# A change to a kernel

A Trainium2 kernel in Tile for eight cores. Each change is traced through the code before it is run; then its result is given, and at the end why.

## The inputs

From the reference program:

~~~python
D_MODEL = 1024
BATCH = 1
SEQ = 512
DEPTH = 1
HEAD_DIM = 64
NSA_HEADS = 8
NSA_KV_GROUPS = 2
NSA_GROUP = NSA_HEADS // NSA_KV_GROUPS
NSA_WIDTH = NSA_HEADS * HEAD_DIM
NSA_KV_WIDTH = NSA_KV_GROUPS * HEAD_DIM
CMP_BLOCK = 32
CMP_STRIDE = 16
CMP_SPAN = CMP_BLOCK // CMP_STRIDE
CMP_HIDDEN = 256
SLC_BLOCK = 64
SLC_RATIO = SLC_BLOCK // CMP_STRIDE
SLC_TOPK = 16
OVERLAP_W = (1, 2, 2, 2, 1)
WINDOW = 512
WIN_QBLOCK = 128
REL_BUCKETS = 32
REL_MAX_DIST = 128
RWKV_HEADS = 8
RWKV_WIDTH = RWKV_HEADS * HEAD_DIM
LORA_W = 64
LORA_A = 64
LORA_G = 128
GN_EPS = 64e-5
D_FF = 2816
CONV_WIDTH = 3
RMS_EPS = 1e-6
NEG_INF = -1e30
FORCE = 1e9
RWKV_SIZES = (RWKV_WIDTH, RWKV_WIDTH, RWKV_WIDTH, LORA_W, LORA_A, LORA_G)
RWKV_IN_WIDTH = sum(RWKV_SIZES)
RWKV_SPLITS = tuple(np.cumsum(RWKV_SIZES)[:-1].tolist())
IN_WIDTH = sum(IN_SIZES)
IN_SPLITS = tuple(np.cumsum(IN_SIZES)[:-1].tolist())
kernel_name = 'hybrid_nsa_rwkv7_convffn'
~~~

The reference program's inputs, by name, type and shape, before any split over the cores:

~~~text
x: bfloat16 [1, 512, 1024]
attn_norm_g: bfloat16 [1, 1024]
w_in: bfloat16 [1, 1024, 5144]
rel_bias: bfloat16 [32, 8]
q_norm_g: bfloat16 [1, 64]
k_norm_g: bfloat16 [1, 64]
cmp_pe_k: bfloat16 [1, 32, 64]
cmp_w1_k: bfloat16 [1, 2048, 256]
cmp_w2_k: bfloat16 [1, 256, 64]
cmp_pe_v: bfloat16 [1, 32, 64]
cmp_w1_v: bfloat16 [1, 2048, 256]
cmp_w2_v: bfloat16 [1, 256, 64]
rwkv_mu: bfloat16 [1, 1792]
rwkv_w0: bfloat16 [1, 512]
rwkv_w2: bfloat16 [1, 64, 512]
rwkv_a0: bfloat16 [1, 512]
rwkv_a2: bfloat16 [1, 64, 512]
rwkv_g2: bfloat16 [1, 128, 512]
rwkv_k_k: bfloat16 [1, 512]
rwkv_k_a: bfloat16 [1, 512]
rwkv_r_k: bfloat16 [1, 8, 64]
rwkv_ln_g: bfloat16 [1, 512]
rwkv_ln_b: bfloat16 [1, 512]
w_proj_a: bfloat16 [1, 512, 1024]
w_proj_b: bfloat16 [1, 512, 1024]
w_out: bfloat16 [1, 1024, 1024]
ffn_norm_g: bfloat16 [1, 1024]
w_up: bfloat16 [1, 1024, 5632]
conv_w: bfloat16 [1, 3, 5632]
conv_b: bfloat16 [1, 5632]
w_down: bfloat16 [1, 2816, 1024]
~~~

## The kernel

This version passes the check below. Parts that the changes do not touch are left out, as marked.

~~~python
import contextlib
import math
import ml_dtypes
import numpy as np
import concourse.bass as bass
from concourse import mybir
BF = mybir.dt.bfloat16
F32 = mybir.dt.float32
AF = mybir.ActivationFunctionType
ALU = mybir.AluOpType
AX = mybir.AxisListType
GROUPS = [list(range(8))]
# ... lines 13 to 34 left out
def _constants():
# ... lines 36 to 53 left out
    offs, cols, n = {}, [], 0
# ... lines 55 to 69 left out
def kernel(tc, ins, outs):
# ... lines 71 to 76 left out
    with contextlib.ExitStack() as stack:
# ... lines 78 to 81 left out
        def S(shape, dt, name):
            return note((wp if name in KEEP else sp).tile(shape, dt, name=name))
        W_ = S
        def B2(name):
            t = note(sp.tile([128, 1024], BF, tag="b2", name=name, bufs=7))
            rings.setdefault("sb_b2", []).append(t[:].tensor.name)
# ... lines 88 to 94 stand in the diff
        HOLD = 0.2
        SPACE = {}
        ENG = {"pe": 0, "dve": 1, "act": 2, "pool": 3, "sp": 4}
# ... lines 98 to 101 left out
        streams = []
        def is_ap(v):
            return hasattr(v, "ap") and hasattr(v, "tensor")
        def region(ap):
# ... lines 106 to 108 left out
            if whole:
                return nm, slice(0, 4), None, 0, 1
            if SPACE[nm] == 1:
                return nm, slice(0, 4), None, 0, 1
            step = SPACE[nm]
            pat = [list(q) for q in ap.ap]
            p0, f0 = divmod(ap.offset, step)
# ... lines 116 to 121 left out
        def note(tile, psum=False):
            n = 1
            for d in tile.shape[1:]:
# ... lines 125 to 133 left out
        def ncols(ap):
            n = 1
            for s in ap.shape[1:]:
                n *= s
            return n
        def psum_of(*aps):
            return any(SPACE.get(a.tensor.name) == 1 for a in aps)
        def cost_of(eng, outs, ins_):
# ... lines 142 to 148 stand in the diff
                if psum_of(o, *ins_):
                    return 0.13 + 0.00096 * n
                if o.dtype == F32 or any(i.dtype == F32 and ncols(i) > 8 for i in ins_):
# ... lines 152 to 158 left out
        def lazy(eng, fn, cost=None, nout=1):
            def f(*a, **k):
                r = Rec()
                r.eng, r.fn, r.a, r.k, r.mark = ENG[eng], fn, a, k, None
                allp = [v for v in list(a) + [v for q, v in k.items() if q not in ("accum_out", "out")] if is_ap(v)]
                outs = ([k["out"]] if "out" in k else []) + allp[:nout if "out" not in k else 0]
                ins_ = allp[nout if "out" not in k else 0:]
                if fn is ttr:
                    outs.append(ins_.pop())
# ... lines 168 to 189 left out
        mm, act, stt = lazy("pe", e_mm), lazy("act", e_act), lazy("dve", e_stt)
        tt, ts, vcopy, ptt = lazy("dve", e_tt), lazy("dve", e_ts), lazy("dve", e_vcopy), lazy("pool", e_ptt)
        tr = lazy("pe", e_tr)
# ... lines 193 to 201 left out
        def rpow(t, np_, nf):
            return pow_(t, mhalf[0:np_, 0:nf])
# ... lines 204 to 206 left out
        def AL(tag, shape, dt=F32):
            r = Alloc(tag, BUFS[tag], lambda: PS(tag, shape, dt), True)
            r.shape, r.dt = shape, dt
            return r
        def TL(shape, dt, name, tag, bufs):
            return Alloc("sb_" + tag, bufs, lambda: sp.tile(shape, dt, tag=tag, name=name, bufs=bufs), False)
        class Wait:
            def __init__(self, *m):
                self.m = m
        class Mark:
            def __init__(self, m):
                self.m = m
# ... lines 219 to 387 left out
        with tc.manual_schedule(engines={E_.SP, E_.PE, E_.DVE, E_.Activation, E_.Pool}):
# ... lines 389 to 396 left out
            ident = C("ident")
# ... lines 398 to 405 left out
            xr = []
# ... lines 407 to 417 left out
            hT = W_([128, 8, 514], BF, "hT")
# ... lines 419 to 457 left out
            gB = W_([128, 2, 64], BF, "gB")
            for j, nm in enumerate(("k_norm_g", "q_norm_g")):
                ld(out=gB[:, j, :], in_=ins[nm][0:1, :].to_broadcast([128, 64]))
            Wkcv = B2("Wkcv")[:].rearrange("p (k j c) -> p k j c", k=8, j=2)
            for j, base in enumerate((512, 640)):
                ld(out=Wkcv[:, :, j, :], in_=wv[:, :, bass.ds(grp + base, 64)])
            RT2 = W_([40, 128], BF, "RT2")
# ... lines 465 to 467 left out
            cw1 = []
            cw2 = []
            for nm in ("k", "v"):
                t = note(sp.tile([128, 16, 256], BF, tag="cw1", name=f"cw1{nm}", bufs=2))
# ... lines 472 to 503 left out
            one1 = W_([128, 1], F32, "one1")
# ... lines 505 to 507 left out
            kcs = []
            for j in range(2):
                kc = S([128, 544], BF, f"kc{j}")
                nc.gpsimd.memset(kc[:, 511:544], 0.0)
                kcs.append(kc)
            zrw = S([1, 64], BF, "zrw")
            vms(zrw[:], 0.0)
            pwz = note(PS("rc", [128, 512]), True)
            rings.setdefault("rc", []).append(pwz[:].tensor.name)
# ... lines 517 to 520 left out
            eng_free[ENG["pool"]] = 12.8
            eng_free[ENG["dve"]] = 10.8
            gcol = W_([128, 8], F32, "gcol")
# ... lines 524 to 541 stand in the diff
                        pt = yield AL(tag, [128, 4, 128])
                        for k in range(4):
                            kk_ = 4 * hh + k
                            yield mm(pt[:, k, :], lhsT=xr[i][:, kk_ * 128:kk_ * 128 + 128], rhs=dgx[:], start=True, stop=True)
                        if hh == 0:
                            yield tt(hT[:, 0:4, dst], pt[:], gcol[:, 0:4].unsqueeze(2).to_broadcast([128, 4, 128]), op=ALU.mult)
                        else:
                            yield ts(hT[:, 4, dst], pt[:, 0, :], gcol[:, 4:5], None, op0=ALU.mult)
                            for k in range(1, 4):
                                yield act(hT[:, 4 + k, dst], pt[:, k, :], AF.Copy, scale=gcol[:, 4 + k:5 + k])
                    yield Mark(f"h{i}")
            c3 = W_([128, 10], F32, "c3")
            mu2 = W_([128, 2], F32, "mu2")
            om2 = W_([128, 2], F32, "om2")
            om3 = W_([128, 3], F32, "om3")
            hwa = W_([128, 2], F32, "hwa")
            ka2 = W_([128, 2], F32, "ka2")
            rkb = W_([128, 128], BF, "rkb")
            relB = W_([33, 128], BF, "relB")
            identf = W_([128, 128], F32, "identf")
            def columns():
                pg = yield AL("n", [128, 8], BF)
                yield tr(pg[:], RTa[:], ident[0:8, 0:8])
                yield vcopy(gcol[:], pg[:])
                yield Mark("gcol")
                pm_ = yield AL("n", [128, 2], BF)
                yield tr(pm_[:], RTm[:], ident[0:2, 0:2])
# ... lines 569 to 574 stand in the diff
                yield vcopy(c3[:], p3[:])
                yield ts(om3[:], c3[:, 7:10], -1.0, 1.0, op0=ALU.mult, op1=ALU.add)
                yield ts(hwa[:], c3[:, 0:2], 0.5, None, op0=ALU.mult)
                yield ts(ka2[:, 0:1], c3[:, 3:4], 0.5, None, op0=ALU.mult)
                yield ts(ka2[:, 1:2], c3[:, 3:4], -0.5, 1.0, op0=ALU.mult, op1=ALU.add)
                yield Mark("cols")
                yield vcopy(relB[:], rel[:].to_broadcast([33, 128]))
                yield Mark("relB")
                yield pcopy(identf[:], ident)
                yield ts(rkb[:], C("onesb"), c3[:, 6:7], None, op0=ALU.mult)
                yield Mark("rkb")
            oT = W_([128, 512], BF, "oT")
            gm = S([128, 512], BF, "gm")
            sgab = W_([128, 8, 2, 64], BF, "sgab")
            ga = W_([128, 8, 2, 64], BF, "ga")
            oR = W_([128, 8, 64], BF, "oR")
            g32 = W_([128, 8], F32, "g32")
            BIG = 3.0e38
            def exchange(dst, src, how, pat):
                def go():
                    with tc.collective(replica_groups=GROUPS, shared_outs=[dst], sems=1) as cc_:
                        (s_,) = cc_.sems
                        inc = cc_.remote_dma_broadcast_einops(dst, src, remote_sem=s_, **{how: pat})
                        cc_.wait_inc(s_, inc, acquire=[dst])
                return custom("pool", go, [dst], [src], 1.6, 0.2)
            xl0 = S([128, 512], BF, "xl0")
            xl1 = S([128, 512], BF, "xl1")
            v3 = lambda t: t[:].rearrange("p (c f) -> p c f", c=2)
            bc2 = lambda ap: ap.unsqueeze(1).to_broadcast([128, 2, 128])
# ... lines 604 to 606 left out
            kp = S([128, 256], BF, "kp")
            rkv = [S([128, 256], BF, f"rkv{j}") for j in range(3)]
            r_, k_, v_ = rkv
# ... lines 610 to 613 left out
            RH = S([128, 4, 128], BF, "RH")
            bl = S([128, 512], BF, "bl")
# ... lines 616 to 621 stand in the diff
                        yield Wait(*(("h0", "h1", "mu2") if hf == 0 else ("h2", "h3")))
                    h0 = hf * 256
                    pl = yield AL(tags[hf], [128, 258])
                    a = 1 if hf == 0 else 0
                    n = 256 if hf == 0 else 257
                    for k in range(8):
                        yield mm(pl[:, 0:n], lhsT=Wl[:, k, j * 128:(j + 1) * 128],
                                 rhs=hT[:, k, 257 + h0 - n:257 + h0], start=k == 0, stop=k == 7)
                    o = n - 256
                    yield act(dst[:, h0:h0 + 256], pl[:, o:o + 256], AF.Identity, scale=om2[:, j:j + 1])
                    yield stt(dst[:, h0 + a:h0 + 256], pl[:, 0:256 - a], mu2[:, j:j + 1], dst[:, h0 + a:h0 + 256],
                              op0=ALU.mult, op1=ALU.add)
            def proj(j, tag):
                p = yield AL(tag, [128, 258])
                for k in range(8):
                    for hf in range(2):
                        yield mm(p[hf * 64:hf * 64 + 64, 0:257], lhsT=Wrkv[:, j, k, :],
                                 rhs=hT[:, k, hf * 256:hf * 256 + 257], start=k == 0, stop=k == 7)
                t = rkv[j]
                yield act(t[:], p[:, 1:257], AF.Identity, scale=om3[:, j:j + 1])
                yield stt(t[:], p[:, 0:256], c3[:, 7 + j:8 + j], t[:], op0=ALU.mult, op1=ALU.add)
# ... lines 643 to 645 left out
            def chain():
                yield from lora(0, xl0, ("ra", "rb"), True)
                tw = bl[0:64, :]
# ... lines 649 to 670 stand in the diff
                    yield mm(pss[:, cc, :], lhsT=ksq[:, cc * 128:cc * 128 + 128], rhs=C("hsel"), start=True, stop=True)
                sse = S([128, 4], F32, "sse")
                yield ts(sse[:], pss[:].rearrange("p a b -> p (a b)"), 1e-24, None, op0=ALU.max)
                yield rpow(sse[:], 128, 4)
                yield scan(cs[:, 1:257], thw[:], one1[:].to_broadcast([128, 256]), 0.0, op0=ALU.add, op1=ALU.add)
                bp = S([128, 4], F32, "bp")
                mids = cs[:, 64:256:128]
                yield ts(bp[:, 0:2], mids, KAPPA, None, op0=ALU.mult)
                yield ts(bp[:, 2:4], mids, -KAPPA, None, op0=ALU.mult)
                Ef = S([128, 2, 130], BF, "Ef")
                Ei = S([128, 2, 128], BF, "Ei")
                for cc in range(2):
                    o = 128 * cc
# ... lines 684 to 702 stand in the diff
                for hf in range(2):
                    R = slice(hf * 64, hf * 64 + 64)
                    H = slice(2 * hf, 2 * hf + 2)
                    pb = yield AL("ra", [128, 2, 128])
                    pbt = yield AL("rb", [128, 2, 128])
                    for cc in range(2):
                        yield mm(pb[:, cc, :], lhsT=AR[R, cc, 0, :], rhs=Bt[R, cc, :], start=True, stop=True)
                    for cc in range(2):
                        yield mm(pbt[:, cc, :], lhsT=Bt[R, cc, :], rhs=AR[R, cc, 0, :], start=True, stop=True)
                    yield act(LabS[:, H, :], pb[:], AF.Copy)
                    yield tt(X[:, H], pbt[:], bc2(C("up1")), op=ALU.mult)
                    yield tt(X[:, H], X[:, H], bc2(ident), op=ALU.add)
                    yield tt(NL[2][:, H], LabS[:, H], bc2(C("lo2")), op=ALU.mult)
# ... lines 716 to 728 stand in the diff
            def inverse(hf, tag):
                H = slice(2 * hf, 2 * hf + 2)
                yield Wait(f"lab{hf}")
                yield tt(NL[4][:, H], LabS[:, H], bc2(C("lo4")), op=ALU.mult)
                for b in (8, 16, 32, 64):
                    yield ptt(NL[b][:, H], LabS[:, H], bc2(C(f"lo{b}")), op=ALU.mult)
                for b in (2, 4, 8, 16, 32, 64):
# ... lines 736 to 740 left out
                    yield act(half_view(Wf[b][:, H], b, 1), pw[:, 0].rearrange("p c (n b) -> p c n b", b=b), AF.Copy)
# ... lines 742 to 756 left out
            def side():
# ... lines 758 to 765 left out
                def gram(c):
                    hf, cc = divmod(c, 2)
                    R = slice(hf * 64, hf * 64 + 64)
# ... lines 769 to 781 left out
                plv = yield AL("rc", [128, 4, 64])
                for c in range(4):
                    yield mm(plv[:, c, :], lhsT=Gm[:, c, 128:256], rhs=tk(3, c), start=True, stop=True)
                yield act(RH[:, :, 64:128], plv[:], AF.Copy)
                yield Mark("rh")
                yield tt(dl[:, 0:1], cs[:, 192:193], cs[:, 64:65], op=ALU.subtract)
                yield tt(dl[0:64, 1:2], cs[0:64, 256:257], cs[0:64, 192:193], op=ALU.subtract)
                yield vcopy(dl[64:128, 1:2], dl[0:64, 1:2])
                yield tt(dl[64:128, 2:3], dl[64:128, 1:2], cs[64:128, 64:65], op=ALU.add)
                yield act(Dc[:, 0:1], dl[:, 0:1], AF.Exp, scale=-KAPPA)
                yield act(Dc[64:128, 2:3], dl[64:128, 2:3], AF.Exp, scale=-KAPPA)
                yield Mark("dc")
                yield Prio(0.15)
                rk = yield TL([128, 256], BF, "rk", "t05s", 1)
                yield tt(rk[:], r_[:], kp[:], op=ALU.mult)
                pbn = yield AL("rc", [128, 256])
                yield mm(pbn[:], lhsT=rkb[:], rhs=rk[:], start=True, stop=True)
                yield tt(rk[:], pbn[:], v_[:], op=ALU.mult)
# ... lines 800 to 819 stand in the diff
            def finish():
                TA = S([128, 4, 128], BF, "TA")
                PM = S([128, 64], BF, "PM")
                Us = {}
                yield Wait("rh", "dc")
                for hf in range(2):
                    yield Wait(f"inv{hf}")
                    ptv = yield AL(("ra", "rb")[hf], [128, 2, 128])
# ... lines 828 to 830 left out
                    if hf == 0:
                        yield vcopy(TA[:, 0:2], ptv[:])
                    else:
                        yield act(TA[:, 2:4], ptv[:], AF.Copy)
                def pm(c):
                    R = slice((c // 2) * 64, (c // 2) * 64 + 64)
                    pP = yield AL("ra", [128, 64])
                    yield mm(pP[R, :], lhsT=TA[:, c, 0:64], rhs=tk(1, c), start=True, stop=True)
                    yield tt(PM[R, :], pP[R, :], ident[R, R], op=ALU.add)
# ... lines 840 to 863 left out
                yield tt(Y2[0:64, 1, :], py2[0:64, 1, :], AR[0:64, 1, 1, :], op=ALU.add)
                yield tt(Y2[64:128], py2[64:128], AR[64:128, :, 1, :], op=ALU.add)
                yns, pys, mvs = [], [], []
                for hf in range(2):
                    R = slice(hf * 64, hf * 64 + 64)
                    py = yield AL(("ra", "rb")[hf], [128, 2, 64])
                    for cc in range(2):
# ... lines 871 to 873 left out
                        if c > 0:
                            yield mm(py[:, cc, :], lhsT=Y2[R, cc, :], rhs=Us[c][R, :], start=False, stop=True)
# ... lines 876 to 879 left out
                        yield bna(mv[:, cc, :], st[:, cc, :])
                    vre = S([128, 2], F32, f"vre{hf}")
# ... lines 882 to 888 stand in the diff
                    for cc in range(2):
                        yield ts(yn[:, cc, :], py[:, cc, :], mv[:, cc, 0:1], vre[:, cc:cc + 1],
                                 op0=ALU.subtract, op1=ALU.mult)
                    pyt = yield AL(("ra", "rb")[hf], [128, 256], BF)
# ... lines 893 to 899 stand in the diff
                yield exchange(oR[64:128], oT[64:128, :].rearrange("p (s f) -> p s f", s=8), "rearrange", A2A)
                yield Prio(0.2)
                yield Wait("cmp", "ga")
                w_ = yield TL([128, 16, 256], BF, "ws", "cw1", 2)
                ws[0] = w_
                mgb_ = w_[:].rearrange("p a b -> p (a b)")[:, 0:512].rearrange("p (c t) -> p c t", c=8)
                for h in range(2):
                    pzb = yield AL("rc", [128, 4, 64])
                    for c in range(4):
                        cc = 4 * h + c
                        for r in range(8):
                            yield mm(pzb[:, c, :], lhsT=Wab[64:128, r, cc * 128:cc * 128 + 128], rhs=oR[64:128, r, :],
# ... lines 912 to 917 stand in the diff
                kn = S([128, 512], BF, "kn")
                qT = S([128, 512], BF, "qT")
                nrs = {}
                yield Wait("relB")
                rvB = yield TL([128, 1024], BF, "rvB", "b2", 7)
                for i in range(2):
                    prv = yield AL("n", [128, 512])
                    yield mm(prv[:], lhsT=relB[:], rhs=oh[0:33, i * 512:(i + 1) * 512], start=True, stop=True)
                    yield act(rvB[:, i * 512:(i + 1) * 512], prv[:], AF.Copy)
                strip = S([128, 896], BF, "strip")
                base = skew_d[0:1, 127:1023]
                sk = bass.AP(base.tensor, base.offset, [[1023, 128], [1, 896]])
# ... lines 930 to 935 stand in the diff
                    for k in range(8):
                        yield mm(pn[:, 0:323], lhsT=hT[:, k, 1 + 128 * i:129 + 128 * i], rhs=Wn[:, k, 0:323],
                                 start=k == 0, stop=k == 7)
                    sq = yield TL([128, 3, 64], F32, "nsq", "nsq", 1)
                    yield act(sq[:].rearrange("p a b -> p (a b)"), pn[:, 0:192], AF.Square)
                    se = yield TL([128, 3], F32, "nse", "nse", 2)
                    yield rsum(se[:], sq[:], axis=AX.X)
                    yield ts(se[:], se[:], 64e-6, None, op0=ALU.add)
                    yield rpow(se[:], 128, 3)
                    yield act(Vt[:, i, :], pn[:, 192:320], AF.Copy)
                    yield act(gts[:, i, :], pn[:, 320:323], AF.Tanh, scale=0.5)
                    nr = yield TL([128, 3, 64], BF, "nnr", "nnr", 2)
                    for j in range(3):
                        yield stt(nr[:, j, :], pn[:, 64 * j:64 * j + 64], se[:, j:j + 1], gB[:, j // 2, :],
                                  op0=ALU.mult, op1=ALU.mult)
                    nrs[i] = nr
                def flip(i):
                    qs = slice(i * 128, i * 128 + 128)
                    nr = nrs[i]
                    pt = yield AL("n", [128, 2, 128], BF)
                    yield tr(pt[:, 0, :], nr[:, 0:2, :].rearrange("p a b -> p (a b)"), ident)
                    for j in range(2):
                        yield tr(pt[64 * j:64 * j + 64, 1, :], nr[:, 2, :], ident)
                    yield act(kn[:, qs], pt[:, 0, :], AF.Copy)
                    yield vcopy(qT[:, qs], pt[:, 1, :])
                yield from project(0)
                yield from project(1)
                yield from flip(0)
                yield from project(2)
# ... lines 965 to 990 stand in the diff
                mx = S([128, 4, 3], F32, "mx")
                sm = S([128, 4, 3], F32, "sm")
                Pts, PTs = {}, {}
                def score(i, j):
                    n = 128 * (i + 1)
                    m0 = (3 - i) * 128
                    R = slice(j * 64, j * 64 + 64)
                    psc = yield AL("n", [128, 512])
                    yield mm(psc[:, 0:n], lhsT=qT[R, i * 128:i * 128 + 128], rhs=kn[R, 0:n], start=True, stop=True)
                    z = yield TL([128, 512], F32, "z", "b2", 7)
                    m_ = mx[:, i, 1 + j:2 + j]
                    s_ = sm[:, i, 1 + j:2 + j]
                    yield ttred(z[:, 0:n], psc[:, 0:n], strip[:, m0:512], -1.0, BIG, ALU.add, ALU.min, m_)
                    P = yield TL([128, 512], BF, "P", "P", 3)
                    yield act(P[:, 0:n], z[:, 0:n], AF.Exp, scale=-1.0, bias=m_, accum_out=s_)
                    Pts[i, j] = P
                def flip_p(i, j):
# ... lines 1008 to 1011 left out
                    dg = yield TL([128, 128], BF, "dg", "dg", 3)
                    yield ts(dg[:], ident, s_, gts[:, i, 1 + j:2 + j], op0=ALU.mult, op1=ALU.mult)
# ... lines 1014 to 1017 left out
                    PT = yield TL([128, 512], BF, "PT", "PT", 3)
                    if j == 0:
                        yield act(PT[:, 0:n], ppt[:, 0:n], AF.Copy)
# ... lines 1021 to 1085 stand in the diff
                Pc = S([128, 4, 31], BF, "Pc")
                for i in range(4):
                    m0 = (3 - i) * 128
                    zc = yield TL([128, 31], F32, "zc", "zc", 2)
                    yield ttred(
                        zc[:], pcs[:, i, 0:31], strip[:, m0 + 31:m0 + 31 + 481:16], -1.0, BIG, ALU.add, ALU.min,
                        mx[:, i, 0:1])
                    yield act(Pc[:, i, :], zc[:], AF.Exp, scale=-1.0, bias=mx[:, i, 0:1], accum_out=sm[:, i, 0:1])
# ... lines 1094 to 1098 left out
                for i in range(4):
                    dg = yield TL([128, 128], BF, "dg", "dg", 3)
                    yield ts(dg[:], ident, sm[:, i, 0:1], gts[:, i, 0:1], op0=ALU.mult, op1=ALU.mult)
                    yield mm(ppc[:, i * 128:i * 128 + 128], lhsT=Pc[:, i, :], rhs=dg[:], start=True, stop=True)
                PTc = S([31, 512], BF, "PTc")
                yield act(PTc[:], ppc[:], AF.Copy)
                yield from flip_p(0, 0)
                yield from flip_p(0, 1)
                yield from pv(0)
# ... lines 1108 to 1113 stand in the diff
                Stream(x_tiles("rb", (1, 3)), 0.0, 24),
                Stream(chain(), 0.0, 24),
# ... lines 1116 to 1123 stand in the diff
            def wsl(n):
                return ws[:, 512 * n:512 * n + 512].rearrange("p (c t) -> p c t", c=8)
            mgb = wsl(0)
# ... lines 1127 to 1130 left out
        pzas = [PS("n", [128, 4, 64]), PS("n", [128, 4, 64])]
        for h in range(2):
            H = slice(4 * h, 4 * h + 4)
# ... lines 1134 to 1139 left out
            e_tt(mer[:, H], mgb[:, H], mg0[:, H], op=ALU.add)
        px2 = [PS("ra", [128, 4, 64]), PS("rb", [128, 4, 64])]
# ... lines 1142 to 1145 left out
        for h in range(2):
            for c in range(8):
                o_ = px2[c // 4][:, c % 4, :]
                if h == 0:
                    e_mm(o_, lhsT=xown[:, c * 128:c * 128 + 128], rhs=ident[0:64, 0:64], start=False, stop=False)
# ... lines 1151 to 1153 left out
        pn2 = PS("rc", [64, 1])
        for h in range(2):
            H = slice(4 * h, 4 * h + 4)
            e_act(sq2[:, H], px2[h][:], AF.Square)
            e_tt(x2g[:, H], px2[h][:], g32[:, H].unsqueeze(2).to_broadcast([128, 4, 64]), op=ALU.mult)
            for k in range(4 * h, 4 * h + 4):
                e_mm(pn2[:], lhsT=sq2[:, k, :], rhs=C("one"), start=k == 0, stop=k == 7)
        n2 = S([64, 1], F32, "n2")
        e_ts(n2[:], pn2[:], 1024e-6, None, op0=ALU.add)
# ... lines 1163 to 1169 stand in the diff
        hall = [S([128, 8, 256], BF, f"hall{h}") for h in range(2)]
        aR = [S([128, 8, 64], BF, f"aR{j}") for j in range(3)]
        yall = S([128, 8, 512], BF, "yall")
        csz = (128, 128, 96)
        h2 = [S([128, 4, 64], BF, f"h2{h}") for h in range(2)]
# ... lines 1175 to 1178 left out
        ) as cc_:
            for h in range(2):
                e_tt(h2[h][:], x2g[:, 4 * h:4 * h + 4], n2r[:].unsqueeze(1).to_broadcast([128, 4, 64]), op=ALU.mult)
                inc = cc_.remote_dma_broadcast_einops(
                    hall[h][:], h2[h][:].rearrange("p k t -> p (k t)"), remote_sem=cc_.sems[h],
                    repeat="R P F -> S P R F")
# ... lines 1185 to 1190 left out
            for hh in range(2):
                R = slice(hh * 64, hh * 64 + 64)
                e_mm(dps[R, :], lhsT=ident[0:64, 0:64], rhs=xown[:, hh * 512:hh * 512 + 512], start=True, stop=False)
            for k in range(8):
                for hh in range(2):
                    R = slice(hh * 64, hh * 64 + 64)
                    e_mm(dps[R, :], lhsT=mer[:, k, :], rhs=Wo[:, k, hh * 512:hh * 512 + 512], start=False, stop=False)
            cw = S([128, 3, 8], F32, "cw")
            for j in range(3):
                cs_ = csz[j]
                pcw = PS("n", [128, 8], BF)
                e_tr(pcw[0:cs_, :], RT4[:, j * 128:j * 128 + cs_], ident[0:8, 0:8])
# ... lines 1203 to 1208 left out
                for k in ks:
                    e_mm(pu_[0:cs_, :], lhsT=Wup[:, v, k, j * 128:j * 128 + cs_],
                       rhs=hall[k // 4][:, :, (k % 4) * 64:(k % 4) * 64 + 64], start=k == 0, stop=k == 7)
# ... lines 1212 to 1218 stand in the diff
                    for v in (1, 0):
                        up(pus[v], j, v, range(4, 8))
                else:
                    for v in (1, 0):
                        up(pus[v], j, v, range(8))
                for v in (1, 0):
                    pu_ = pus[v]
                    col = (cw if v else cwh)
                    t = sp.tile([128, 512], F32, tag=f"cv{v}", name=f"cv{v}", bufs=2)
                    e_act(t[0:cs_, :], pu_[0:cs_, :], AF.Identity, scale=col[0:cs_, j, 3 * v + 2:3 * v + 3],
                        bias=col[0:cs_, j, 6 + v:7 + v])
                    e_stt(t[0:cs_, 1:512], pu_[0:cs_, 0:511], col[0:cs_, j, 3 * v + 1:3 * v + 2], t[0:cs_, 1:512],
                        op0=ALU.mult, op1=ALU.add)
                    e_stt(t[0:cs_, 2:512], pu_[0:cs_, 0:510], col[0:cs_, j, 3 * v:3 * v + 1], t[0:cs_, 2:512],
                        op0=ALU.mult, op1=ALU.add)
                    cv[v] = t
                tg = sp.tile([128, 512], F32, tag="tg", name="tg", bufs=2)
                e_act(tg[0:cs_, :], cv[1][0:cs_, :], AF.Tanh, scale=0.5)
                e_stt(tg[0:cs_, :], tg[0:cs_, :], 1.0, cv[1][0:cs_, :], op0=ALU.add, op1=ALU.mult)
# ... lines 1238 to 1243 left out
            for j in range(3):
                cs_ = csz[j]
                for r in range(8):
                    for hh in range(2):
                        R = slice(hh * 64, hh * 64 + 64)
# ... lines 1249 to 1253 left out
            inc = cc_.remote_dma_broadcast_einops(
                yall[:], yo[:], remote_sem=cc_.sems[5], repeat="R P F -> S P R F")
# ... lines 1256 to 1259 left out
~~~

## The check

Each version is built for the chip and then run in the instruction-level simulator with its race detector on. The run must end, and the outputs must be finite and agree with the reference within bounds. A version can fail by a data race, a semaphore race, a deadlock, NaN or inf, wrong values, a read of memory that it has not written, or a refusal by the build. The simulator fills memory that was never written with NaN and refuses most reads of bytes that still belong to an earlier tile. Tile gives a tile its slot at its first write; tiles of one tag take their slots in the order in which the code first writes them, while other ready work may be reordered; a deadlock over slots is found when the kernel is built. The race detector takes semaphore waits and drains, with what follows from them, as order. Queue order serves between TensorE's matmuls and transposes, except in the row-tile case below; on another engine it does not order a compute instruction's write after an earlier compute instruction's read, whatever the distance. It also counts as data races, when nothing orders them, two engines on one PSUM bank and 32-partition quadrant, reads included; two matmuls from different row tiles of one tiling mode into one bank and quadrant; and two Pool instructions in which different Q7 cores both read or both write the same 16 partitions, the cores being counted from each operand's start partition. A wait on an engine's compute instruction covers its earlier compute instructions. Most reads of SBUF or PSUM bytes last written under another tensor's name are refused, padding included.

## Change 1, to the kernel above

~~~diff
--- before.py
+++ after.py
@@ -88,7 +88,7 @@
             return t
         def T(shape, dt, name, tag, bufs):
             return sp.tile(shape, dt, tag=tag, name=name, bufs=bufs)
-        BUFS = {"ra": 2, "rb": 2, "rc": 1, "n": 2, "o": 1}
+        BUFS = {"ra": 1, "rb": 1, "rc": 1, "k": 1, "n": 3, "o": 1}
         def PS(tag, shape, dt=F32):
             return pp.tile(shape, dt, tag=tag, name="ps" + tag, bufs=BUFS[tag])
         LAT = 0.17
@@ -142,7 +142,7 @@
             o = outs[0]
             n = max([ncols(o)] + ([ncols(i) for i in ins_[:1]] if eng in ("dve", "act") else []))
             if eng == "pe":
-                return max(n * (0.00026 if o.shape[0] <= 64 else 0.00052), 0.03) + 0.008
+                return max(n * (0.00032 if o.shape[0] <= 64 else 0.00064), 0.03) + 0.008
             if eng == "dve":
                 if n <= 8:
                     return 0.07
@@ -524,18 +524,21 @@
             Gm = S([128, 4, 384], BF, "Gm")
             tok = S([128, 4, 2, 128], BF, "tok")
             junk = [Gm[:].rearrange("p a b -> p (a b)")[:, 0:1024], tok[:].rearrange("p a b c -> p (a b c)")]
+            dgxs = [S([128, 128], BF, f"dgx{i}") for i in range(4)]
+            def stats(i):
+                ss = S([128, 1], F32, f"ss{i}")
+                if i == 1:
+                    yield stt(junk[1], xr[i][:], 1.0, xr[i][:], op0=ALU.mult, op1=ALU.mult, accum_out=ss[:])
+                else:
+                    yield act(junk[0], xr[i][:], AF.Square, accum_out=ss[:])
+                yield ts(ss[:], ss[:], 1.0 / 1024, 1e-6, op0=ALU.mult, op1=ALU.add)
+                yield rpow(ss[:], 128, 1)
+                yield ts(dgxs[i][:], ident, ss[:], None, op0=ALU.mult)
+                yield Mark(f"s{i}")
             def x_tiles(tag, tiles):
                 for i in tiles:
-                    ss = S([128, 1], F32, f"ss{i}")
-                    if i == 1:
-                        yield stt(junk[1], xr[i][:], 1.0, xr[i][:], op0=ALU.mult, op1=ALU.mult, accum_out=ss[:])
-                    else:
-                        yield act(junk[0], xr[i][:], AF.Square, accum_out=ss[:])
-                    ms = S([128, 1], F32, f"ms{i}")
-                    yield ts(ms[:], ss[:], 1.0 / 1024, 1e-6, op0=ALU.mult, op1=ALU.add)
-                    yield rpow(ms[:], 128, 1)
-                    dgx = S([128, 128], BF, f"dgx{i}")
-                    yield ts(dgx[:], ident, ms[:], None, op0=ALU.mult)
+                    dgx = dgxs[i]
+                    yield Wait(f"s{i}")
                     yield Wait("gcol")
                     dst = slice(1 + 128 * i, 129 + 128 * i)
                     for hh in range(2):
@@ -569,6 +572,7 @@
                 yield vcopy(mu2[:], pm_[:])
                 yield ts(om2[:], mu2[:], -1.0, 1.0, op0=ALU.mult, op1=ALU.add)
                 yield Mark("mu2")
+                yield Wait("h3")
                 p3 = yield AL("n", [128, 10], BF)
                 yield tr(p3[0:64, :], RT3[:], ident[0:10, 0:10])
                 yield tr(p3[64:128, :], RT3[:], ident[0:10, 0:10])
@@ -616,6 +620,7 @@
             dl = S([128, 4], F32, "dl")
             Dc = S([128, 4], F32, "Dc")
             ws = [None]
+            sh = {}
             def lora(j, dst, tags, waits=False):
                 for hf in range(2):
                     if waits:
@@ -649,22 +654,23 @@
                 for hf in range(2):
                     yield act(tw[:, hf * 256:hf * 256 + 256], xl0[0:64, hf * 256:hf * 256 + 256], AF.Tanh)
                 yield Wait("cols")
-                yield from proj(1, "ra")
+                yield from proj(1, "rc")
+                yield Mark("k1")
                 pz = yield AL("rb", [128, 256])
                 for hf in range(2):
                     yield mm(pz[hf * 64:hf * 64 + 64, :], lhsT=w2a2[0:64, :], rhs=tw[:, hf * 256:hf * 256 + 256],
                              start=True, stop=True)
                 thw = S([128, 256], F32, "thw")
                 yield act(thw[:], pz[:], AF.Tanh, scale=0.5, bias=hwa[:, 0:1])
-                pza = yield AL("rb", [128, 256])
+                pza = yield AL("ra", [128, 256])
                 for hf in range(2):
                     yield mm(pza[hf * 64:hf * 64 + 64, :], lhsT=w2a2[64:128, :],
                              rhs=xl0[64:128, hf * 256:hf * 256 + 256], start=True, stop=True)
                 kk = S([128, 256], BF, "kk")
                 yield ts(kk[:], k_[:], c3[:, 2:3], None, op0=ALU.mult)
-                ksq = yield TL([128, 256], BF, "ksq", "t05", 3)
+                ksq = yield TL([128, 256], BF, "ksq", "t05", 2)
                 yield act(ksq[:], kk[:], AF.Square)
-                tha = yield TL([128, 256], BF, "tha", "t05", 3)
+                tha = S([128, 256], BF, "tha")
                 yield act(tha[:], pza[:], AF.Tanh, scale=0.5, bias=hwa[:, 1:2])
                 pss = yield AL("rb", [128, 2, 2])
                 for cc in range(2):
@@ -684,19 +690,20 @@
                     yield act(Ef[:, cc, 0:129], cs[:, o:o + 129], AF.Exp, scale=-KAPPA, bias=bp[:, cc:cc + 1])
                     yield act(Ei[:, cc, :], cs[:, o + 1:o + 129], AF.Exp, scale=KAPPA, bias=bp[:, 2 + cc:3 + cc])
                 Ep = Ef[:, :, 0:128]
-                E = Ef[:, :, 1:129]
-                ag = yield TL([128, 256], BF, "ag", "t05", 3)
+                sh.update(tha=tha, Ei=Ei, E=Ef[:, :, 1:129])
+                yield Mark("ef")
+                ag = yield TL([128, 256], BF, "ag", "t05", 2)
                 yield ts(ag[:], tha[:], -0.5, -0.5, op0=ALU.mult, op1=ALU.add)
                 ssb = S([128, 4, 64], BF, "ssb")
                 yield vcopy(ssb[:], sse[:].unsqueeze(2).to_broadcast([128, 4, 64]))
-                kin = yield AL("rb", [128, 256])
+                kin = yield AL("ra", [128, 256])
                 for cc in range(2):
                     yield mm(kin[:, cc * 128:cc * 128 + 128],
                              lhsT=ssb[:, 2 * cc:2 * cc + 2, :].rearrange("p a b -> p (a b)"), rhs=ident,
                              start=True, stop=True)
                 kkn = S([128, 256], BF, "kkn")
                 yield tt(kkn[:], kk[:], kin[:], op=ALU.mult)
-                bv = yield TL([128, 256], BF, "bv", "t05", 3)
+                bv = yield TL([128, 256], BF, "bv", "t05", 2)
                 yield tt(bv[:], kkn[:], ag[:], op=ALU.mult)
                 yield tt(AR[:, :, 0, :], v3(kkn), Ep, op=ALU.mult)
                 yield tt(Bt[:], v3(bv), Ei[:], op=ALU.mult)
@@ -716,13 +723,16 @@
                     yield tt(XT[:, H], LabS[:, H], bc2(C("lo1")), op=ALU.mult)
                     yield tt(XT[:, H], XT[:, H], bc2(ident), op=ALU.add)
                     yield Mark(f"lab{hf}")
-                yield from proj(0, "ra")
+            def side0():
+                yield Wait("h0", "h1", "h2", "h3", "cols", "k1")
+                yield from proj(0, "k")
+                yield from proj(2, "k")
+                yield Wait("ef")
+                tha, Ei, E = sh["tha"], sh["Ei"], sh["E"]
                 yield tt(AR[:, :, 1, :], v3(r_), E, op=ALU.mult)
-                kp1 = yield TL([128, 256], BF, "kp1", "t05", 3)
-                yield ts(kp1[:], tha[:], ka2[:, 0:1], ka2[:, 1:2], op0=ALU.mult, op1=ALU.add)
-                yield tt(kp[:], kp1[:], k_[:], op=ALU.mult)
+                yield ts(kp[:], tha[:], ka2[:, 0:1], ka2[:, 1:2], op0=ALU.mult, op1=ALU.add)
+                yield tt(kp[:], kp[:], k_[:], op=ALU.mult)
                 yield tt(Kt[:], v3(kp), Ei[:], op=ALU.mult)
-                yield from proj(2, "ra")
                 yield Mark("ark")
             def half_view(t, b, which):
                 return t.rearrange("p c (n two b) -> p c n two b", two=2, b=b)[:, :, :, which, :]
@@ -800,20 +810,24 @@
                 for hf in range(2):
                     yield ts(bl[64:128, hf * 256:hf * 256 + 256], rk[hf * 64:hf * 64 + 64, :],
                              c3[hf * 64:hf * 64 + 64, 5:6], None, op0=ALU.add)
-                yield from lora(1, xl1, ("rc", "rc"))
+                yield Mark("bl")
+            def gates():
+                yield Wait("h0", "h1", "h2", "h3", "mu2")
+                yield from lora(1, xl1, ("o", "o"))
                 yield act(xl1[:], xl1[:], AF.Tanh, scale=0.5)
                 yield ts(xl1[:], xl1[:], 0.5, 0.5, op0=ALU.mult, op1=ALU.add)
-                pgm = yield AL("rc", [128, 512])
+                pgm = yield AL("o", [128, 512])
                 yield mm(pgm[64:128, :], lhsT=g2s[:], rhs=xl1[:], start=True, stop=True)
                 yield act(gm[64:128], pgm[64:128], AF.Copy)
                 yield Mark("gm")
                 for j in range(2):
-                    pgt2 = yield AL("rc", [128, 8, 64])
+                    pgt2 = yield AL("o", [128, 8, 64])
                     for k in range(8):
                         yield mm(pgt2[:].rearrange("p a b -> p (a b)"), lhsT=Wgab[:, j, k, :], rhs=hT[:, k, 1:513],
                                  start=k == 0, stop=k == 7)
                     yield act(sgab[:, :, j, :], pgt2[:], AF.Tanh, scale=0.5)
                     yield pts(sgab[:, :, j, :], sgab[:, :, j, :], 0.5, 0.5, op0=ALU.mult, op1=ALU.add)
+                yield Mark("gt")
                 yield exchange(ga[:].rearrange("p r a t -> p r (a t)"), sgab[:].rearrange("p r a t -> p r (a t)"),
                                "rearrange", A2A)
                 yield Mark("ga")
@@ -882,7 +896,7 @@
                     yield ts(vre[:], mv[:, :, 1], 64e-5, None, op0=ALU.add)
                     yield rpow(vre[:], 128, 2)
                     pys.append((py, mv, vre))
-                yield Wait("gm")
+                yield Wait("gm", "bl")
                 for hf in range(2):
                     py, mv, vre = pys[hf]
                     yn = S([128, 2, 64], BF, f"yn{hf}")
@@ -893,7 +907,7 @@
                     for cc in range(2):
                         yield tr(pyt[64:128, cc * 128:cc * 128 + 128], yn[:, cc, :], ident)
                     H = slice(hf * 256, hf * 256 + 256)
-                    yb = yield TL([128, 256], BF, f"yb{hf}", "t05", 3)
+                    yb = yield TL([128, 256], BF, f"yb{hf}", "t05", 2)
                     yield stt(yb[64:128], pyt[64:128], c3[64:128, 4:5], bl[64:128, H], op0=ALU.mult, op1=ALU.add)
                     yield tt(oT[64:128, H], yb[64:128], gm[64:128, H], op=ALU.mult)
                 yield Mark("rwkv")
@@ -912,6 +926,68 @@
                                      start=r == 0, stop=r == 7)
                     H = slice(4 * h, 4 * h + 4)
                     yield tt(mgb_[:, H], pzb[:], ga[:, H, 1, :], op=ALU.mult)
+            def compress():
+                yield Wait("ark", "gB")
+                p2 = yield AL("k", [128, 40], BF)
+                yield tr(p2[:], RT2[:], ident[0:40, 0:40])
+                pe_bf = W_([128, 32], BF, "pe_bf")
+                yield vcopy(pe_bf[:], p2[:, 0:32])
+                yield ts(g32[:], p2[:, 32:40], 32.0, None, op0=ALU.mult)
+                pc = yield AL("k", [128, 512])
+                for k in range(8):
+                    yield mm(pc[:], lhsT=Wkcv[:, k].rearrange("p a b -> p (a b)"), rhs=hT[:, k, 1:513],
+                             start=k == 0, stop=k == 7)
+                xbs = []
+                for j in range(2):
+                    R = slice(64 * j, 64 * j + 64)
+                    kc = kcs[j]
+                    yield act(kc[0:64, 0:512], pc[R], AF.Copy)
+                    yield vcopy(kc[64:128, 0:511], pc[R, 1:512])
+                    xb = S([128, 16, 31], BF, f"xb{j}")
+                    src = bass.AP(kc[:].tensor, kc[:].offset, [list(kc[:].ap[0]), [2, 16], [16, 31]])
+                    yield ptt(
+                        xb[:], src, pe_bf[:, 16 * j:16 * j + 16].unsqueeze(2).to_broadcast([128, 16, 31]), op=ALU.add)
+                    xbs.append(xb)
+                def compress1(j):
+                    for hh in range(2):
+                        for q in range(16):
+                            yield mm(phd[:, j, hh, 0:31], lhsT=cw1[j][:, q, hh * 128:hh * 128 + 128],
+                                     rhs=xbs[j][:, q, :], start=q == 0, stop=q == 15)
+                phd = yield AL("k", [128, 2, 2, 32])
+                yield from compress1(0)
+                yield from compress1(1)
+                yield Mark("cmp")
+                a0 = math.sqrt(2.0 / math.pi)
+                hv = phd[:, :, :, 0:31]
+                xh5 = S([128, 2, 2, 31], F32, "xh5")
+                yield act(xh5[:], hv, AF.Copy, scale=0.5)
+                x2_ = S([128, 2, 2, 31], F32, "x2_")
+                yield act(x2_[:], hv, AF.Square)
+                fl = lambda t: t[:].rearrange("p a b c -> p (a b c)")
+                yield ts(fl(x2_), fl(x2_), 2 * a0 * 0.044715, 2 * a0, op0=ALU.mult, op1=ALU.add)
+                yield tt(fl(x2_), fl(x2_), fl(xh5), op=ALU.mult)
+                yield act(fl(x2_), fl(x2_), AF.Tanh)
+                hid = S([128, 2, 2, 31], BF, "hid")
+                yield stt(fl(hid), fl(x2_), 1.0, fl(xh5), op0=ALU.add, op1=ALU.mult)
+                pkv = yield AL("k", [31, 2, 64])
+                for j in range(2):
+                    for hh in range(2):
+                        yield mm(pkv[:, j, :], lhsT=hid[:, j, hh, :], rhs=cw2[j][:, hh, :], start=hh == 0, stop=hh == 1)
+                kse = S([31, 1], F32, "kse")
+                kjk = S([31, 64], F32, "kjk")
+                yield act(kjk[:], pkv[:, 0, :], AF.Square, accum_out=kse[:])
+                yield ts(kse[:], kse[:], 64e-6, None, op0=ALU.add)
+                yield rpow(kse[:], 31, 1)
+                vc = S([31, 64], BF, "vc")
+                yield act(vc[:], pkv[:, 1, :], AF.Copy)
+                kct = S([31, 64], BF, "kct")
+                yield stt(kct[:], pkv[:, 0, :], kse[:], gB[0:31, 0, :], op0=ALU.mult, op1=ALU.mult)
+                pkt = yield AL("k", [64, 31], BF)
+                yield tr(pkt[:], kct[:], ident[0:31, 0:31])
+                kcn = S([64, 31], BF, "kcn")
+                yield vcopy(kcn[:], pkt[:])
+                sh.update(vc=vc, kcn=kcn)
+                yield Mark("kcn")
             def attention():
                 Vt = S([128, 4, 128], BF, "Vt")
                 gts = S([128, 4, 3], F32, "gts")
@@ -930,6 +1006,7 @@
                 yield custom("sp", lambda: e_ld(out=skew_d[:, :], in_=rvB[:]), [skew_d[:, :]], [rvB[:]], 0.4, 2.5)
                 yield custom("sp", lambda: (e_ld(out=strip[:], in_=sk), ld_late()), [strip[:]], [sk], 0.4, 2.5)
                 yield pts(gB[:, 0, :], gB[:, 0, :], 8.0, None, op0=ALU.mult)
+                yield Mark("gB")
                 def project(i):
                     yield Wait(f"h{i}")
                     pn = yield AL("n", [128, 324])
@@ -965,26 +1042,6 @@
                 yield from flip(1)
                 yield from project(3)
                 yield from flip(2)
-                p2 = yield AL("n", [128, 40], BF)
-                yield tr(p2[:], RT2[:], ident[0:40, 0:40])
-                pe_bf = W_([128, 32], BF, "pe_bf")
-                yield vcopy(pe_bf[:], p2[:, 0:32])
-                yield ts(g32[:], p2[:, 32:40], 32.0, None, op0=ALU.mult)
-                pc = yield AL("n", [128, 512])
-                for k in range(8):
-                    yield mm(pc[:], lhsT=Wkcv[:, k].rearrange("p a b -> p (a b)"), rhs=hT[:, k, 1:513],
-                             start=k == 0, stop=k == 7)
-                xbs = []
-                for j in range(2):
-                    R = slice(64 * j, 64 * j + 64)
-                    kc = kcs[j]
-                    yield act(kc[0:64, 0:512], pc[R], AF.Copy)
-                    yield vcopy(kc[64:128, 0:511], pc[R, 1:512])
-                    xb = S([128, 16, 31], BF, f"xb{j}")
-                    src = bass.AP(kc[:].tensor, kc[:].offset, [list(kc[:].ap[0]), [2, 16], [16, 31]])
-                    yield ptt(
-                        xb[:], src, pe_bf[:, 16 * j:16 * j + 16].unsqueeze(2).to_broadcast([128, 16, 31]), op=ALU.add)
-                    xbs.append(xb)
                 yield from flip(3)
                 yield ts(gts[:], gts[:], 0.5, 0.5, op0=ALU.mult, op1=ALU.add)
                 yield tt(gts[:, :, 0], gts[:, :, 0], C("valid"), op=ALU.mult)
@@ -1021,65 +1078,30 @@
                     else:
                         yield vcopy(PT[:, 0:n], ppt[:, 0:n])
                     PTs[i, j] = PT
-                po = yield AL("o", [64, 512])
-                yield mm(po[:], lhsT=zrw[:], rhs=hT[0:1, 0, 1:513], start=True, stop=False)
                 def pv(i):
                     for j in range(2):
                         for kb in range(i + 1):
                             yield mm(po[:, i * 128:i * 128 + 128], lhsT=Vt[:, kb, j * 64:j * 64 + 64],
                                      rhs=PTs[i, j][:, kb * 128:kb * 128 + 128], start=False, stop=False)
-                def compress1(j):
-                    for hh in range(2):
-                        for q in range(16):
-                            yield mm(phd[:, j, hh, 0:31], lhsT=cw1[j][:, q, hh * 128:hh * 128 + 128],
-                                     rhs=xbs[j][:, q, :], start=q == 0, stop=q == 15)
                 yield from score(3, 0)
                 yield from score(3, 1)
-                phd = yield AL("n", [128, 2, 2, 32])
-                yield from compress1(0)
-                yield from compress1(1)
-                yield Mark("cmp")
                 yield from flip_p(3, 0)
-                a0 = math.sqrt(2.0 / math.pi)
-                hv = phd[:, :, :, 0:31]
-                xh5 = yield TL([128, 2, 2, 31], F32, "xh5", "nsq", 1)
-                yield act(xh5[:], hv, AF.Copy, scale=0.5)
-                x2_ = S([128, 2, 2, 31], F32, "x2_")
-                yield act(x2_[:], hv, AF.Square)
-                fl = lambda t: t[:].rearrange("p a b c -> p (a b c)")
-                yield ts(fl(x2_), fl(x2_), 2 * a0 * 0.044715, 2 * a0, op0=ALU.mult, op1=ALU.add)
-                yield tt(fl(x2_), fl(x2_), fl(xh5), op=ALU.mult)
-                yield act(fl(x2_), fl(x2_), AF.Tanh)
-                hid = S([128, 2, 2, 31], BF, "hid")
-                yield stt(fl(hid), fl(x2_), 1.0, fl(xh5), op0=ALU.add, op1=ALU.mult)
                 yield from flip_p(3, 1)
                 yield from score(2, 0)
                 yield from score(2, 1)
+                yield Wait("gt")
+                po = yield AL("o", [64, 512])
+                yield mm(po[:], lhsT=zrw[:], rhs=hT[0:1, 0, 1:513], start=True, stop=False)
                 yield from pv(3)
-                pkv = yield AL("n", [31, 2, 64])
-                for j in range(2):
-                    for hh in range(2):
-                        yield mm(pkv[:, j, :], lhsT=hid[:, j, hh, :], rhs=cw2[j][:, hh, :], start=hh == 0, stop=hh == 1)
-                kse = S([31, 1], F32, "kse")
-                kjk = S([31, 64], F32, "kjk")
-                yield act(kjk[:], pkv[:, 0, :], AF.Square, accum_out=kse[:])
-                yield ts(kse[:], kse[:], 64e-6, None, op0=ALU.add)
-                yield rpow(kse[:], 31, 1)
-                vc = S([31, 64], BF, "vc")
-                yield act(vc[:], pkv[:, 1, :], AF.Copy)
-                kct = S([31, 64], BF, "kct")
-                yield stt(kct[:], pkv[:, 0, :], kse[:], gB[0:31, 0, :], op0=ALU.mult, op1=ALU.mult)
                 yield from flip_p(2, 0)
                 yield from flip_p(2, 1)
                 yield from score(1, 0)
                 yield from score(1, 1)
-                pkt = yield AL("n", [64, 31], BF)
-                yield tr(pkt[:], kct[:], ident[0:31, 0:31])
-                kcn = S([64, 31], BF, "kcn")
-                yield vcopy(kcn[:], pkt[:])
                 yield from pv(2)
                 yield from flip_p(1, 0)
                 yield from flip_p(1, 1)
+                yield Wait("kcn")
+                vc, kcn = sh["vc"], sh["kcn"]
                 pcs = yield AL("n", [128, 4, 32])
                 for i in range(4):
                     yield mm(pcs[:, i, 0:31], lhsT=qT[0:64, i * 128:i * 128 + 128], rhs=kcn[:], start=True, stop=True)
@@ -1108,6 +1130,7 @@
                 yield mm(po[:], lhsT=vc[:], rhs=PTc[:], start=False, stop=True)
                 yield act(oT[0:64, :], po[:], AF.Copy)
                 yield exchange(oR[0:64], oT[0:64, :].rearrange("p (s f) -> p s f", s=8), "rearrange", A2A)
+            streams += [Stream(stats(i), 0.0, 8) for i in range(4)]
             streams += [
                 Stream(columns(), 0.0, 16),
                 Stream(x_tiles("ra", (0, 2)), 0.0, 24),
@@ -1116,8 +1139,11 @@
                 Stream(inverse(0, "ra"), 0.0, 16),
                 Stream(inverse(1, "rb"), 0.0, 16),
                 Stream(finish(), 0.0, 24),
+                Stream(side0(), 0.05, 24),
                 Stream(side(), 0.05, 24),
                 Stream(attention(), 0.1, 48),
+                Stream(compress(), 0.1, 48),
+                Stream(gates(), 0.2, 24),
             ]
             schedule()
             ws = ws[0][:].rearrange("p a b -> p (a b)")
@@ -1163,7 +1189,7 @@
         e_rpow(n2[:], 64, 1)
         n2b = S([64, 128], F32, "n2b")
         e_vcopy(n2b[:], n2[:].to_broadcast([64, 128]))
-        n2r = PS("ra", [128, 64])
+        n2r = PS("k", [128, 64])
         e_mm(n2r[:], lhsT=n2b[:], rhs=identf[0:64, 0:64], start=True, stop=True)
         early.close()
         sp = stack.enter_context(tc.sbuf_pool(name="late", bufs=1, reuse_waits="tile"))
@@ -1212,7 +1238,7 @@
             for j in range(3):
                 cs_ = csz[j]
                 cv = {}
-                pus = {1: PS("ra", [128, 512]), 0: PS("rb", [128, 512])}
+                pus = {1: PS("n", [128, 512]), 0: PS("n", [128, 512])} if j != 1 else {1: PS("ra", [128, 512]), 0: PS("rb", [128, 512])}
                 if j == 0:
                     for v in (1, 0):
                         up(pus[v], j, v, range(4))
~~~

### Trace

1. The hunks, in order.
- `BUFS`: ra 2→1, rb 2→1, n 2→3, new tag k with 1.
- `cost_of`: PE cost constants only.
- `x_tiles` splits into `stats(i)` (writes `ss{i}`, `dgxs[i]`, marks `s{i}`) and the transposing part; `ms{i}` goes.
- `columns`: `Wait("h3")` before `p3`.
- `sh = {}` is added.
- `chain`: `proj(1)` goes to rc and marks k1; `pza` and `kin` move to ra; t05 goes 3→2; `tha` becomes its own tile; mark ef.
- The tail of `chain` becomes `side0`, on tag k.
- The end of `side` becomes `gates`, on tag o, with marks gm, gt, ga; what is left of `side` ends with mark bl.
- `finish` also waits for bl; `yb` uses t05 with 2.
- `compress` is cut out of `attention`, on tag k; `po` is allocated after `Wait("gt")`.
- Streams are added; `n2r` goes to k; `pus` uses n,n / ra,rb / n,n.

2. PSUM space. Before: 2+2+1+2+1 = 8 banks. After: 1+1+1+1+3+1 = 8. PSUM has 8 banks per partition, so the total fits exactly. The largest new k tile is `pc` [128,512] fp32, 2 KiB, one bank. `phd` is 2·2·32 = 128 words. SBUF growth is about 512 B for `tha` and 496 B for `xh5`, less 512 B from t05 and 16 B from `ms`: small.

3. Does any stream hold two tiles of a one-slot tag? In `chain`, `pz` (rb) is read by the Tanh into `thw` before `pss` (rb) is requested; `pza` (ra) is read by `tha` before `kin` (ra); `kin` is read by `kkn` before `pb` (ra). For hf=0, `pb` and `pbt` are consumed by `LabS` and `X`; hf=1 takes the same slots afterwards. In `finish`, `py` sits in ra and rb. At hf=0 both `ts` into `yn` read `py` before `pyt` takes ra; at hf=1 the same holds on rb. In `lora(1, xl1, ("o","o"))` the `stt` closes the first `pl` before the second is requested. Printed uses close; the middle of `finish` is left out.

4. Tag k. `side0`: the tile of `proj(0)` is read by its act and stt, then `proj(2)` takes the slot and is read likewise, then ark. `compress` begins with `Wait("ark", "gB")`, so `p2` comes after. `p2` is read twice, then `pc`; `pc` is read by four copies, then `phd`; `phd` by `xh5` and `x2_`, then `pkv`; `pkv` by `kjk`, `vc` and `kct`, then `pkt`. Each last reader precedes the next request. In the tail, `n2r` is the next k tile, after `schedule()`.

5. Tag o. Could `po` be taken while `gates` still needs it? `po` now follows `Wait("gt")`, and gt follows the last read of `pgt2`. `gates` waits only for h0..h3 and mu2, none of which needs attention. Conversely, `po` is zeroed by the `zrw` matmul with start=True before `pv(3)`, the first accumulation. No cycle, and no missing first write.

6. The wait graph. gcol comes from `columns` ahead of `Wait("h3")`; h3 needs s1, s3 and gcol only. Then cols, relB, rkb. `chain` needs h0..h3, mu2, then cols. k1 follows `proj(1)`; `side0` needs k1 and ef, both marked before `chain` waits for anything from `side0`. gB needs relB; `compress` needs ark and gB; `attention` waits for gt and kcn; `finish` waits for rh, dc, inv, gm, bl, cmp and ga. kcn depends on no tile of `attention` after gB. The graph has no cycle. Holding relB back until h3 only delays attention.

7. Moved reads through `sh`. `sh.update(tha=..., Ei=..., E=...)` stands after the loop that yields both Exp instructions, and `side0` reads after `Wait("ef")`. `k_` was written by `proj(1)`, before k1. `kp` is written by `ts` and then updated in place by `tt`. `vc` and `kcn` go into `sh` before the mark kcn.

8. What did ark carry with it? Formerly it stood after lab0 and lab1 in one stream, so it implied that `AR[:, :, 0, :]` and `Bt` were written. Now `side0` can mark ark once ef is past, while `chain` still has ag, `ssb`, `kin`, `kkn`, `bv` ahead of those writes. Could `side` read `Bt` or `AR` first? The start of `side` and the body of `gram` are left out, so whether it also waits for a lab mark cannot be decided. The printed part of `side` reads `Gm`, `tk(3, c)`, `cs`, `r_`, `kp` and `v_`; of those `cs` precedes ef, and `r_`, `kp` and `v_` precede ark. `finish` waits for `inv{hf}`, and `inverse` for `lab{hf}`. This remains the open point.

9. `compress` against `finish`: `ws` takes a cw1 slot after `Wait("cmp", ...)`, and cmp follows all 2·2·16 = 64 matmuls on `cw1`. `gB[:, 0, :]` is scaled by 8 before the mark gB, so `kct` sees the scaled value as before. `g32` is written in `compress` and read after `schedule()`.

10. `junk`: three Square activations write `Gm`, one `stt` writes `tok`. `side`'s real writes follow h0..h3, and each h needs its s. The four `dgxs[i]` are separate tiles, each written before `s{i}`.

11. t05 with two slots: `ksq`, ag, bv, yb0, yb1. `ksq` is read by `pss` before ag; ag is read by bv's `tt`; bv takes `ksq`'s slot, yb0 takes ag's, yb1 takes bv's after `Bt`. Every printed user passes 2, so the count agrees.

12. The last part: `pzas` takes two n slots, read by h=1; j=0 and j=2 take n, j=1 takes ra and rb, whose `px2` was last read by `sq2` and `x2g`. With three n slots, two live `pus` fit, and `pcw` is short-lived. Matmuls into `proj`'s tile use output partitions 0–63 and 64–127 at full K: column tiles, not row tiles. `ptt` and `pts` touch only SBUF, as GpSimd requires, since by the Trainium skill's PSUM page it cannot access PSUM.

13. Weighing. Banks, slots, waits and first writes close wherever they are printed. The riskiest new access is `po` on the shared o bank, closed by `Wait("gt")`. The remaining doubt is step 8, an early ark for `side`, which would show as a read of unwritten bytes. No printed line establishes that failure, so a pass is expected, with that reservation.

Verdict before the run: it passes the check (chance of passing: 62 in 100).

### Result

The version passed the check.

## Why change 1 passed

A near version deadlocked:

~~~text
concourse.bass_interp.DeadlockException: Deadlock detected!
Tile pso_970 (needed by I-1093, InstMatmult from kernel.py::299) is waiting for a slot of tag 'o' of pool 'ps' (bufs=1); all of that tag's slots are held by pso_952.
If the tiles on a line above must be live at the same time, raise bufs= for their tag or give some of them another tag.
Core 0, ins I-1103, InstMatmult from kernel.py::299 deadlocked waiting for instruction I-1093, InstMatmult from kernel.py::299 to start in instruction I-1103
Core 0, ins I-1105, InstMatmult from kernel.py::299 deadlocked waiting for instruction I-1103, InstMatmult from kernel.py::299 to start in instruction I-1105
[cut]
~~~

From that version to this one:

~~~diff
--- before.py
+++ after.py
@@ -828,4 +828,5 @@
                     yield act(sgab[:, :, j, :], pgt2[:], AF.Tanh, scale=0.5)
                     yield pts(sgab[:, :, j, :], sgab[:, :, j, :], 0.5, 0.5, op0=ALU.mult, op1=ALU.add)
+                yield Mark("gt")
                 yield exchange(ga[:].rearrange("p r a t -> p r (a t)"), sgab[:].rearrange("p r a t -> p r (a t)"),
                                "rearrange", A2A)
@@ -1078,6 +1079,4 @@
                         yield vcopy(PT[:, 0:n], ppt[:, 0:n])
                     PTs[i, j] = PT
-                po = yield AL("o", [64, 512])
-                yield mm(po[:], lhsT=zrw[:], rhs=hT[0:1, 0, 1:513], start=True, stop=False)
                 def pv(i):
                     for j in range(2):
@@ -1091,4 +1090,7 @@
                 yield from score(2, 0)
                 yield from score(2, 1)
+                yield Wait("gt")
+                po = yield AL("o", [64, 512])
+                yield mm(po[:], lhsT=zrw[:], rhs=hT[0:1, 0, 1:513], start=True, stop=False)
                 yield from pv(3)
                 yield from flip_p(2, 0)
~~~

The tightest place is tag `o`, which has one slot in `BUFS` and two users among the streams. `gates` takes it five times: two `pl` tiles of `lora(1, xl1, ("o", "o"))`, then `pgm`, then `pgt2` twice. `attention` holds it with `po` from the `zrw` matmul to the copy into `oT`.

`po` is released only after the last matmul with `vc`, so after `Wait("kcn")`. `gates` and `attention` are separate streams (0.2 and 0.1 in their `Stream` lines), and in the near version no printed mark or wait orders them on the slot.

The line that keeps it right is `yield Wait("gt")`, just before `po = yield AL("o", [64, 512])`. `yield Mark("gt")` follows the loop whose `pts` comes after the last read of `pgt2`, so `po` is first written when `gates` has finished with `o`. `gates` waits only for h0 to h3 and mu2, so no cycle comes back.

The near version lacks both lines and writes `po` ahead of the scores. Its build stops with a `pso` tile that waits for tag `o` with bufs=1, the slot being held by another `pso`. Which of them is `po` the message does not say; the repair, which only puts `po` behind `gt`, points to `po` and a tile of `gates`. The rule, one live tile per slot, is in the message.

On a chip. No chip run of this version is shown, and a pass in the simulator leaves that open.

The trace in hindsight. The forecast was right. Step 5 decided it: it named `po` against `gates` on `o` and closed it with `Wait("gt")`.

Step 12's "`pcw` is short-lived" is not shown: `pcw` also takes an `n` slot, three requests in its loop, and its readers are left out. Nothing printed makes it false, and the pass agrees with it.

Step 6's "The graph has no cycle" rested partly on left-out lines of `side` and `finish`; step 3 limited itself to the printed uses. Step 8 left open whether `side` could read `AR` or `Bt` too early after ark; the pass settles that the check found no such read.

To carry over. When a one-slot PSUM tag is shared between two independently scheduled streams, find the wait that places one stream's long-lived tile after the other stream's last read, and check that the waiting stream owes the other nothing.
